# A change to a kernel

A Trainium2 kernel in raw Bass. Each change is traced through the code before it is run; then its result is given, and at the end why.

## The inputs

From the reference program:

~~~python
D_MODEL = 2048
BATCH = 1
SEQ = 256
DEPTH = 2
MIX_WIDTH = D_MODEL
N_MIXERS = 4
GROUP_WIDTH = MIX_WIDTH // N_MIXERS
FN_HEADS = 4
FN_HEAD_DIM = GROUP_WIDTH // FN_HEADS
S5_GROUP_CH = 16
S5_GROUPS = GROUP_WIDTH // S5_GROUP_CH
S5_STATE = 64
HEAD_DIM = 128
ATT_HEADS = GROUP_WIDTH // HEAD_DIM
KV_HEADS = ATT_HEADS // 2
Q_BLOCK = 128
GRID_W = 64
ROPE_THETA = 10000.0
AXIS_ROT_DIM = HEAD_DIM // 2
RW_HEAD_DIM = 64
RW_HEADS = GROUP_WIDTH // RW_HEAD_DIM
RW_DECAY_LORA = 32
RW_AICL_LORA = 32
RW_GATE_LORA = 96
RW_GN_EPS = 64e-5
PEER_HEADS = 8
PEER_KEY_DIM = 128
PEER_HALF = PEER_KEY_DIM // 2
PEER_N_KEYS = 128
PEER_EXPERTS = PEER_N_KEYS * PEER_N_KEYS
PEER_TOPK = 16
PEER_CHUNK = 128
NORM_EPS = 1e-6
COL_SIZES = (GROUP_WIDTH, GROUP_WIDTH, ATT_HEADS * HEAD_DIM, KV_HEADS * HEAD_DIM,
             KV_HEADS * HEAD_DIM, GROUP_WIDTH, GROUP_WIDTH, GROUP_WIDTH, GROUP_WIDTH)
PROJ_WIDTH = sum(COL_SIZES)
kernel_name = 'hymba_style_hybrid_encoder_peer'
~~~

The reference program's inputs, by name, type and shape:

~~~text
x: float32 [1, 256, 2048]
norm_mix: float32 [2, 2048]
w_in: float32 [2, 2048, 4096]
fourier_w: float32 [2, 512, 512]
s5_lam_re: float32 [2, 2, 32, 64]
s5_lam_im: float32 [2, 2, 32, 64]
s5_log_step: float32 [2, 2, 32]
s5_b_re: float32 [2, 2, 32, 64, 16]
s5_b_im: float32 [2, 2, 32, 64, 16]
s5_c_re: float32 [2, 2, 32, 16, 64]
s5_c_im: float32 [2, 2, 32, 16, 64]
s5_d: float32 [2, 32, 16]
s5_w_glu: float32 [2, 512, 512]
attn_q_norm: float32 [2, 128]
attn_k_norm: float32 [2, 128]
rwkv_mu: float32 [2, 4, 2, 512]
rwkv_w0: float32 [2, 2, 512]
rwkv_w1: float32 [2, 2, 512, 32]
rwkv_w2: float32 [2, 2, 32, 512]
rwkv_a0: float32 [2, 2, 512]
rwkv_a1: float32 [2, 2, 512, 32]
rwkv_a2: float32 [2, 2, 32, 512]
rwkv_g1: float32 [2, 512, 96]
rwkv_g2: float32 [2, 96, 512]
rwkv_k_k: float32 [2, 512]
rwkv_k_a: float32 [2, 512]
rwkv_r_k: float32 [2, 8, 64]
rwkv_ln_w: float32 [2, 512]
rwkv_ln_b: float32 [2, 512]
branch_norm: float32 [2, 2048]
w_out: float32 [2, 2048, 2048]
norm_ffn: float32 [2, 2048]
peer_w_query: float32 [2, 2048, 1024]
peer_sub_keys: float32 [2, 8, 2, 128, 64]
peer_u: float32 [2, 16384, 2048]
peer_v: float32 [2, 16384, 2048]
~~~

## The kernel

This version passes the check below. Parts that the changes do not touch are left out, as marked.

~~~python
import math
from contextlib import ExitStack
import numpy as np
import concourse.bass as bass
from concourse import mybir
P = 128
F32 = mybir.dt.float32
U32 = mybir.dt.uint32
ALU = mybir.AluOpType
ACT = mybir.ActivationFunctionType
AX = mybir.AxisListType
DEPTH, SEQ, D = 2, 256, 2048
TB = SEQ // P
KT = D // P
GW = 512
GT = GW // P
# ... lines 17 to 47 left out
for _name, _n in (("norm_mix", 16), ("norm_ffn", 16), ("mu", 32), ("w0", 8), ("a0", 8), ("k_k", 4), ("k_a", 4),
                  ("r_k", 4), ("ln_w", 4), ("ln_b", 4), ("branch", 16), ("s5_d", 4), ("q_norm", 1), ("k_norm", 1)):
# ... lines 50 to 53 left out
def constants(mixing):
    p = np.arange(P)[:, None]
    q = np.arange(P)[None, :]
    parts = {"ident": p == q, "ones": np.ones((P, P)), "heads": p // RH == q // RH}
# ... lines 58 to 67 left out
    sq = np.concatenate([2 * np.pi * (p + b * P) * t[None, :] / SEQ for b in range(TB)], 1).reshape(P, TB, SEQ)
    parts["dft_seq"] = np.concatenate([np.cos(sq), -np.sin(sq)], 2).reshape(P, TB * 2 * SEQ)
# ... lines 70 to 79 left out
    parts["eps"] = np.full((P, 1), NORM_EPS)
# ... lines 81 to 91 left out
    def __call__(self, instruction, sem=None, wait=True):
# ... lines 93 to 97 left out
def build(nc, t, out):
    _, where = constants(False)
    whole = ExitStack()
    with whole:
# ... lines 102 to 106 left out
        def sb(stack, name, shape, dt=F32):
            return stack.enter_context(nc.sbuf_tensor(name, shape, dt))
# ... lines 109 to 115 left out
        def c(name, a=None, b=None):
            lo, hi = where[name]
            return consts[:, lo if a is None else lo + a:hi if b is None else lo + b]
        def col(name, i=0, n=1):
            at = ROWS[name][0] + i
            return pcol[:, at:at + n]
# ... lines 122 to 134 left out
        with nc.Fori(0, DEPTH) as layer:
            rw = ExitStack()
            ycT = sb(rw, "ycT", [P, 16, SEQ])
# ... lines 138 to 141 left out
            mixers(nc, t, layer, sem, sb, ps, c, col, x, pcol, mus, mixT, rwT, ycT)
            mix.close()
            arena = sb(rw, "arena", [P, 9 * 1024])
            bank = ps(rw, "bank", [P, 8, 512])
            out_w = {"place": arena[:, 0:8192].rearrange("p (i k n) -> p i k n", i=2, k=HALF_K),
                     "in": [sem(f"out_w_in{i}") for i in range(2)], "used": sem("out_w_used")}
            rwkv(nc, t, layer, sem, sb, bank, c, col, mus, rwT, ycT, arena, out_w)
# ... lines 149 to 151 left out
            at = lambda name, shape, kb: nc.alloc_sbuf_tensor_at(name, shape, F32, offset=low + kb * KB)
            query = {"w": at("query_w", [P, WRING, KT, P], 56), "skT": at("skT", [P, PEER_H, KEYS], 4),
                     "sk": at("rt_sk", [P, PEER_H, 2, KEYS // 2], 0), "squares": at("rt_squares", [P, GW], 8),
                     "rms": sb(rw, "rms", [P, 3, TB]), "w_in": [sem(f"query_in{i}") for i in range(WRING)]}
            hT = [ycT[:, 4 * g:4 * g + 4] for g in range(4)]
            route(nc, t, layer, sem, sb, bank, c, col, x, ycT, hT, query, out_w)
# ... lines 158 to 176 left out
def mixers(nc, t, layer, sem, sb, ps, c, col, x, pcol, mus, mixT, rwT, ycT):
# ... lines 178 to 189 left out
    with ExitStack() as st:
# ... lines 191 to 211 left out
        y = ycT[:, 4:8, :]
        bank = ps(st, "pj_bank", [P, 8, 512])
# ... lines 214 to 223 left out
        S = arena[:, 0:2048].rearrange("p (h b n) -> p h b n", h=4, b=TB)
# ... lines 225 to 233 left out
        ROW_SRC = [("norm_mix", t["norm_mix"]), ("norm_ffn", t["norm_ffn"]), ("mu", t["rwkv_mu"]), ("w0", t["rwkv_w0"]),
                   ("a0", t["rwkv_a0"]), ("k_k", t["rwkv_k_k"]), ("k_a", t["rwkv_k_a"]), ("r_k", t["rwkv_r_k"]),
                   ("ln_w", t["rwkv_ln_w"]), ("ln_b", t["rwkv_ln_b"]), ("branch", t["branch_norm"]),
                   ("s5_d", t["s5_d"]), ("q_norm", t["attn_q_norm"]), ("k_norm", t["attn_k_norm"])]
        with nc.Block() as block:
# ... lines 239 to 273 left out
            def _(pe):
                mmul, tr = nc.tensor.matmul, nc.tensor.transpose
# ... lines 276 to 289 left out
                def parts(first, count):
                    for part in range(first, min(first + count, PARTS * len(PIECES))):
                        n, r = divmod(part, PARTS)
                        m, kh = divmod(r, 2)
# ... lines 294 to 297 left out
                        for k in range(8 * kh, 8 * kh + 8):
                            mm = mmul(pj_bank[:, n % 2, m * SEQ:m * SEQ + SEQ], piece[:, n % 2, k, m * P:m * P + P],
                                      hT[:, k, :], start=(m == 0 and k == 0), stop=(k == KT - 1), skip_group_check=True)
# ... lines 301 to 318 left out
                def drive(i, half):
# ... lines 320 to 322 left out
                    for j in (2 * half, 2 * half + 1):
                        for part in range(2):
                            mm = mmul(bu[:, j, part * SEQ:part * SEQ + SEQ], BT[32 * j:32 * j + 32, part, d * 4 + ct, :],
                                      mixT[32 * j:32 * j + 32, T_B + ct, :], start=(part == 0), stop=True,
                                      skip_group_check=True)
                    mm.then_inc(bu_mm, 1)
                def read_out(i, half):
# ... lines 330 to 333 left out
                    for j in (2 * half, 2 * half + 1):
                        for part in range(2):
                            mm = mmul(yb[32 * j:32 * j + 32, 0:SEQ], CT[:, part, d * 4 + ct, 32 * j:32 * j + 32],
                                      work[:, part, j * SEQ:j * SEQ + SEQ], start=(d == 0 and part == 0),
                                      stop=(d == 1 and part == 1), skip_group_check=True)
# ... lines 339 to 357 left out
                for g in range(3):
                    o = begin()
                    end(mmul(o, c("ones"), flat(qb)[:, g * 512:g * 512 + 512], start=True, stop=True))
                pe.wait_ge(tables_in, 16)
                for h_ in range(4):
                    o = begin()
                    for b in range(TB):
                        mm = mmul(o[:, b * 256:b * 256 + 256], mixT[:, T_A + h_, b * P:b * P + P], mt("dft_ch"),
                                  start=(b == 0), stop=True, skip_group_check=True)
# ... lines 367 to 369 left out
                for g in range(3):
                    o = begin()
                    end(mmul(o, mt("rot"), flat(qk)[:, g * 512:g * 512 + 512], start=True, stop=True))
# ... lines 373 to 379 left out
                for hp in range(2):
                    o = begin()
                    for e in range(2):
                        for b in range(TB):
                            for part in range(2):
                                at = (b * 2 + part) * SEQ
                                mm = mmul(o[:, e * 256:e * 256 + 256], Z[:, 2 * hp + e, b, part * P:part * P + P],
                                          mt("dft_seq", at, at + SEQ), start=(e == 0 and b == 0 and part == 0),
                                          stop=(b == 1 and part == 1), skip_group_check=True)
                    end(mm)
                pe.wait_ge(rope_ready, 1)
                for h_ in range(4):
                    o = begin()
                    for b in range(TB):
                        mm = mmul(o[:, b * 256:b * 256 + 256], qa[:, h_, b * P:b * P + P], qa[:, 4 + h_ // 2, :],
                                  start=(b == 0), stop=True, skip_group_check=True)
# ... lines 396 to 398 left out
                for mp in range(2):
                    o = begin()
                    for e in range(2):
                        for k in range(GT):
                            m = 2 * mp + e
                            mm = mmul(o[:, e * 256:e * 256 + 256], wf[:, k, m * P:m * P + P], fT[:, k, :],
                                      start=(e == 0 and k == 0), stop=(k == GT - 1), skip_group_check=True)
# ... lines 406 to 417 left out
                for mp in range(2):
                    for e in range(2):
                        m = 2 * mp + e
                        for k in range(GT):
                            mm = mmul(bank[:, 4 + mp, e * 256:e * 256 + 256], wglu[:, k, m * P:m * P + P], y[:, k, :],
                                      start=(e == 0 and k == 0), stop=(k == GT - 1), skip_group_check=True)
                    mm.then_inc(glu_mm, 1)
                pe.wait_ge(unit_out, 23)
                for hp in range(2):
                    o = begin()
                    for e in range(2):
                        h_ = 2 * hp + e
                        for k in range(TB):
                            mm = mmul(o[:, e * 256:e * 256 + 256], vt[:, k, h_ // 2, :], PT_[:, h_, k, :],
                                      start=(e == 0 and k == 0), stop=(k == 1), skip_group_check=True)
# ... lines 433 to 435 left out
            def _(act):
                do = Steps(act, act_own)
                A = nc.scalar
                for b in range(TB):
                    do(A.activation(work[:, 0:2, :].rearrange("p a n -> p (a n)"), x[:, b, :], ACT.Square,
                                    accum_out=ssq[:, b:b + 1]))
                    do(A.activation(ssq[:, 2 + b:3 + b], ssq[:, b:b + 1], ACT.Sqrt, scale=1.0 / D, bias=c("eps")), rms_ready)
# ... lines 443 to 475 left out
                for g in range(3):
                    take(flat(qa)[:, g * 512:g * 512 + 512], ACT.Sqrt, scale=1.0 / HEAD, bias=c("eps"))
# ... lines 478 to 488 left out
                for h_ in range(4):
                    for b in range(TB):
                        i = 2 * h_ + b
                        do(A.activation(Pr[:, h_, b, :], S[:, h_, b, :], ACT.Exp, scale=SCALE,
                                        bias=st8[:, 1, i:i + 1], accum_out=st8[:, 2, i:i + 1]), exps_ready, wait=False)
                for mp in range(2):
                    take(flat(ycT[:, 2 * mp:2 * mp + 2]))
# ... lines 496 to 501 left out
                for hp in range(2):
                    take(flat(ycT[:, 8 + 2 * hp:10 + 2 * hp]))
# ... lines 504 to 548 left out
            def _(dve):
                do = Steps(dve, dve_own)
                V = nc.vector
                for b in range(TB):
                    dve.wait_ge(rms_ready, b + 1)
                    do(V.reciprocal(ssq[:, 4 + b:5 + b], ssq[:, 2 + b:3 + b]))
# ... lines 555 to 564 left out
                for b in range(TB):
                    for q in range(4):
                        dve.wait_ge(hT_mm, 4 * b + q + 1)
                        do(V.tensor_tensor(hT[:, 4 * q:4 * q + 4, b * P:b * P + P],
                                           bank[:, 4 * b + q, :].rearrange("p (k s) -> p k s", k=4),
                                           col("norm_mix", 4 * q, 4).unsqueeze(2).to_broadcast([P, 4, P]), ALU.mult),
# ... lines 571 to 575 left out
                mu = col("mu", 0, 32).rearrange("p (i s g) -> p i s g", i=4, s=2)
# ... lines 577 to 609 left out
                do(V.reciprocal(v[:, 13], v[:, 13]))
# ... lines 611 to 630 left out
                def finish(i):
                    ct = order[i][0]
                    do(V.scalar_tensor_tensor(y[:, ct, :], mixT[:, T_B + ct, :], col("s5_d", ct), yb[:, 0:SEQ],
# ... lines 634 to 670 left out
                do(V.reciprocal(qa, qa))
                for i in range(6):
                    do(V.scalar_tensor_tensor(qk[:, i, :], mixT[:, T_Q + i, :], col("q_norm" if i < 4 else "k_norm"),
# ... lines 674 to 684 left out
                do(V.reciprocal(st8[:, 3], st8[:, 2]))
                p8 = Pr.rearrange("p h b n -> p (h b) n")
                do(V.tensor_tensor(p8, p8, st8[:, 3].unsqueeze(2).to_broadcast([P, 8, SEQ]), ALU.mult), prob_ready)
                for i in range(GT):
                    token_shift(nc, do, col, mus, rwT, ycT[:, 12 + i, :], 3, i)
                dve.wait_ge(glu_out, 2)
                do(V.tensor_tensor(flat(y), flat(y), sig, ALU.mult))
def token_shift(nc, do, col, mus, rwT, dst, kind, i):
    V, src = nc.vector, rwT[:, 4 * kind + i, :]
    do(V.tensor_scalar(dst, src, mus[:, 4 * kind + i:4 * kind + i + 1], None, ALU.mult))
    do(V.scalar_tensor_tensor(dst[:, 1:], src[:, :-1], col("mu", 8 * kind + i), dst[:, 1:], ALU.mult, ALU.add))
    do(V.scalar_tensor_tensor(dst[:, :-1], src[:, 1:], col("mu", 8 * kind + 4 + i), dst[:, :-1], ALU.mult, ALU.add))
OUT_PIECES = [(n, kh) for kh in range(2) for n in range(4)]
# ... lines 698 to 700 left out
def out_piece(nc, t, layer, out_w, engine, i):
    n, kh = OUT_PIECES[i]
    engine.dma_start(out_w["place"][:, i % 2], t["w_out"][layer][kh * HALF_K * P:(kh + 1) * HALF_K * P, n * GW:(n + 1) * GW]
                     .rearrange("(k p) n -> p k n", p=P)).then_inc(out_w["in"][i % 2], 16)
def out_products(nc, out_w, bank, pe, ycT, i, first, last):
    n, kh = OUT_PIECES[i]
    if first == 0:
        pe.wait_ge(out_w["in"][i % 2], 16 * (i // 2 + 1))
    for j in range(first, last):
        b, k = divmod(j, HALF_K)
        mm = nc.tensor.matmul(bank[:, out_bank(n) + b, :], ycT[:, kh * HALF_K + k, b * P:b * P + P], out_w["place"][:, i % 2, k, :],
                              start=(kh == 0 and k == 0), stop=(kh == 1 and k == HALF_K - 1), skip_group_check=True)
    if last == TB * HALF_K:
        mm.then_inc(out_w["used"], 1)
def rwkv(nc, t, layer, sem, sb, bank, c, col, mus, rwT, ycT, arena, out_w):
    both = lambda *names: [f"{n}{d}" for n in names for d in range(2)]
    PE_EV = (["trV"] + both("pa", "pc", "nn") + ["trA"] + both("vp", "sq2") + ["trB", "trK"]
             + both("sq4", "w2", "w4", "sq8", "w8", "x", "no", "z", "qy", "gh"))
    ACT_EV = ["trV", "trA"] + both("vp", "sq2") + ["trB", "trK"] + both("sq4", "sq8", "x", "no", "gh")
    DVE_EV = both("pa", "pc", "nn", "w2", "w4", "w8", "z", "qy", "gh")
# ... lines 721 to 723 left out
    up_mm, up_out, kq_ready, kq_mm, root_out, prepared = [sem("rw_" + n) for n in ("up_mm", "up_out", "kq", "kq_mm",
                                                                                  "kk_root", "prepared")]
    pe_ev, act_ev, dve_ev = sem("rw_pe"), sem("rw_act"), sem("rw_dve")
    state_mm, out_mm, state_ready, y_ready = sem("rw_state_mm"), sem("rw_out_mm"), sem("rw_state"), sem("rw_y_ready")
    norm_sq, norm_mm, norm_root = sem("rw_norm_sq"), sem("rw_norm_mm"), sem("rw_norm_root")
    stat_mm, root_ready, sqd_ready = sem("rw_stat_mm"), sem("rw_root"), sem("rw_sqd")
    dve_own, act_own, sq_d_ready = sem("rw_dve_own"), sem("rw_act_own"), sem("rw_sq_d")
    Q = 2 * GT
    with ExitStack() as st:
        w1 = sb(st, "rw_w1", [P, GT, P])
        g1 = sb(st, "rw_g1", [P, GT, 96])
        w2 = sb(st, "rw_w2", [P, GW])
        g2 = sb(st, "rw_g2", [96, GW])
        low = sb(st, "rw_low", [P, SEQ])
        lowg = sb(st, "rw_lowg", [96, SEQ])
        zs = ycT[:, 12:16, :]
# ... lines 740 to 753 stand in the diff
        R = sb(st, "rw_r", [P, 2, 4, P])
        mats = {n: arena[:, 1024 * i:1024 * i + 1024].rearrange("p (d j k) -> p d j k", d=2, j=4)
                for i, n in enumerate(("NT", "NTo", "Rb", "Aak", "Rk", "N", "N2T", "N2", "W"))}
        mats["N4T"], mats["N4"], mats["N8"] = mats["NT"], mats["N"], mats["N2T"]
        Yo = mats["N2"]
        Bt = sb(st, "rw_bt", [P, 2, TB, P])
        Kt = sb(st, "rw_kt", [P, 2, TB, P])
        Vt = sb(st, "rw_vt", [P, TB, P])
        G = sb(st, "rw_G", [P, NCH, Q, RH])
        QT = sb(st, "rw_QT", [P, Q, SEQ])
        yin = sb(st, "rw_yin", [P, GT, SEQ])
        bonus = sb(st, "rw_bonus", [P, GT, SEQ])
        gt = sb(st, "rw_gt", [P, GT, SEQ])
        S = arena[:, 8192:9216].rearrange("p (d q k) -> p d q k", d=2, q=Q)
        sq_d, rstd_d = spare, kq
# ... lines 769 to 773 left out
        with nc.Block() as block:
# ... lines 775 to 789 left out
                        sp.wait_ge(out_w["used"], i - 1)
                    out_piece(nc, t, layer, out_w, sp, i)
            @block.tensor
            def _(pe):
                mmul, tr = nc.tensor.matmul, nc.tensor.transpose
                pe.wait_ge(w_in, 80)
                for k in range(GT):
                    mmul(bank[:, 0, 0:SEQ], w1[:, k, :], zs[:, k, :], start=(k == 0), stop=(k == GT - 1))
                for k in range(GT):
                    mm = mmul(bank[0:96, 1, 0:SEQ], g1[:, k, :], zs[:, k, :], start=(k == 0), stop=(k == GT - 1))
                mm.then_inc(low_mm, 1)
                def head_sums(i, which):
                    pe.wait_ge(kq_ready, 2 * i + which + 1)
                    mmul(bank[:, 6 + which, 0:SEQ], c("heads"), kq[:], start=True, stop=True).then_inc(kq_mm, 1)
                pe.wait_ge(low_out, 3)
# ... lines 805 to 816 stand in the diff
                    for u in range(4):
# ... lines 818 to 824 stand in the diff
                    AR = ARs[:, i % 2]
                    dve = lambda name: pe.wait_ge(dve_ev, at(DVE_EV, i, name))
                    act = lambda name: pe.wait_ge(act_ev, at(ACT_EV, i, name))
                    ev = lambda mm: mm.then_inc(pe_ev, 1)
                    last = i == GT - 1
                    pe.wait_ge(prepared, i + 1)
                    for b in range(TB):
                        mm = tr(bank[:, 6, b * P:b * P + P], sv[:, b * P:b * P + P], c("ident"))
                    ev(mm)
                    if i:
                        pe.wait_ge(dve_ev, at(DVE_EV, i - 1, "gh1"))
                        pe.wait_ge(act_ev, at(ACT_EV, i - 1, "gh1"))
                    def pairs(d, left, banks):
                        for b in range(TB):
                            for e in range(2):
                                r = slice(RH * e, RH * e + RH)
                                mm = mmul(bank[:, banks[e], b * 256:b * 256 + 256], left[r, d, b * P:b * P + P],
                                          AR[r, d, b, :, :].rearrange("p a s -> p (a s)"), start=(b == 0), stop=True,
                                          skip_group_check=True)
                        ev(mm)
                    def product(d, b, left, right):
                        for j in range(4):
                            mm = mmul(bank[:, b, j * P:j * P + P], left[:, d, j, :], right[:, d, j, :],
                                      start=(j == 0), stop=True, skip_group_check=True)
                        return mm
                    pairs(0, BH, (0, 1))
                    pairs(1, BH, (2, 3))
                    pairs(0, KH, (4, 5))
                    dve("pa0")
                    pairs(1, KH, (0, 1))
                    for d in range(2):
                        dve(("pa1", "pc0")[d])
                        for b in range(TB):
                            for e in range(2):
                                r = slice(RH * e, RH * e + RH)
                                mm = mmul(bank[:, 2 + 2 * d + e, b * P:b * P + P], AR[r, d, b, 0, :], BH[r, d, b * P:b * P + P],
                                          start=(b == 0), stop=True, skip_group_check=True)
# ... lines 862 to 870 left out
                    for d in range(2):
                        for j in range(4):
                            e, b = divmod(j, 2)
                            mm = mmul(bank[:, d, j * RH:j * RH + RH], mats["Aak"][:, d, j, :],
                                      Vt[:, b, e * RH:e * RH + RH], start=(j == 0), stop=True, skip_group_check=True)
                        ev(mm)
                    for d in range(2):
                        dve(f"nn{d}")
                        product(d, 2 + 2 * d, mats["N"], mats["NT"])
                        ev(product(d, 3 + 2 * d, mats["NT"], mats["N"]))
                    turn("trB", 6, lambda d, b: BTc[:, d, b * P:b * P + P])
                    act("trA")
                    turn("trK", 7, lambda d, b: KTc[:, d, b * P:b * P + P])
                    for d in range(2):
                        act(f"sq2{d}")
                        product(d, 2 * d, mats["N2"], mats["N2T"])
# ... lines 887 to 895 stand in the diff
                        ev(product(d, d, mats["N4"], mats["W"]))
                    for d in range(2):
                        ev(product(d, 2 + d, mats["N4T"], mats["N4"]))
                    for d in range(2):
                        act(f"sq8{d}")
                        dve(f"w4{d}")
                        ev(product(d, 4 + d, mats["N8"], mats["W"]))
                    for d in range(2):
                        dve(f"w8{d}")
                        ev(product(d, d, mats["W"], R))
                    for d in range(2):
                        act(f"x{d}")
                        ev(product(d, 2 + d, mats["NTo"], R))
                    for d in range(2):
                        act(f"no{d}")
# ... lines 911 to 913 left out
                    for d in range(2):
                        dve(f"z{d}")
                        for b in range(TB):
                            for e in range(2):
                                j, rows = 2 * e + b, slice(RH * e, RH * e + RH)
                                mmul(bank[rows, d, b * P:b * P + P], R[:, d, j, RH:P], mats["Rb"][:, d, j, :],
                                     start=(b == 0), stop=True, skip_group_check=True)
                                mmul(bank[rows, d, 256 + b * P:384 + b * P], R[:, d, j, 0:RH], mats["Rb"][:, d, j, :],
                                     start=False, stop=False, skip_group_check=True)
                                mm = mmul(bank[rows, d, 256 + b * P:384 + b * P], Vt[:, b, e * RH:e * RH + RH],
                                          mats["Rk"][:, d, j, :], start=False, stop=True, skip_group_check=True)
                        ev(mm)
                    act("trK")
                    for d in range(2):
# ... lines 928 to 930 left out
                        for b in range(TB):
                            for e in range(2):
                                rows = slice(RH * e, RH * e + RH)
                                for step in ("G", "H: U", "H: V"):
                                    for q in range(CPB):
                                        j, k = 2 * e + b, slice(CH * q, CH * q + CH)
                                        o = bank[rows, 2 + q, b * P:b * P + P]
                                        if step == "G":
                                            mmul(o[:, 0:RH], R[k, d, j, RH:P], Bt[k, d, b, rows], start=(b == 0), stop=True,
                                                 skip_group_check=True)
                                        elif step == "H: U":
                                            mmul(o[:, RH:P], Bt[k, d, b, rows], R[k, d, j, 0:RH], start=False, stop=False,
                                                 skip_group_check=True)
                                        else:
                                            mm = mmul(o[:, RH:P], Kt[k, d, b, rows], Vt[k, b, rows], start=False, stop=True,
                                                      skip_group_check=True)
# ... lines 947 to 949 left out
                for n in range(NCH):
                    pe.wait_ge(state_ready, n + 1)
                    if n < NCH - 1:
                        for q in range(Q):
                            for e in range(2):
                                r = slice(RH * e, RH * e + RH)
                                mm = mmul(bank[r, 4 + n % 2, q * RH:q * RH + RH], G[r, n, q, :], S[r, n % 2, q, :],
                                          start=(q == 0), stop=True, skip_group_check=True)
                        mm.then_inc(state_mm, 1)
                    for q in range(Q):
# ... lines 960 to 962 left out
                        for e in range(2):
                            r = slice(RH * e, RH * e + RH)
                            mm = mmul(bank[r, 2 * d + i // 2, at_:at_ + CH], S[r, n % 2, q, :], QT[r, q, ch * CH:ch * CH + CH],
                                      start=(n == 0 and i % 2 == 0), stop=True, skip_group_check=True)
                    mm.then_inc(out_mm, 1)
                wo = lambda i, first, last: out_products(nc, out_w, bank, pe, ycT, i, first, last)
                wo(0, 0, 3)
                pe.wait_ge(y_ready, 1)
                for g in range(2):
                    mm = mmul(bank[:, 4 + g, :], c("heads"), flat(yin[:])[:, g * 512:g * 512 + 512], start=True, stop=True)
# ... lines 973 to 975 left out
                for g in range(2):
                    mm = mmul(bank[:, 4 + g, :], c("heads"), sqd[:, g * 512:g * 512 + 512], start=True, stop=True)
# ... lines 978 to 981 left out
                for k in range(GT):
                    mm = mmul(bank[:, 4, 0:SEQ], c("ones"), sq_d[:, k, :], start=(k == 0), stop=(k == GT - 1))
# ... lines 984 to 987 left out
            def _(act):
# ... lines 989 to 993 left out
                do(A.activation(lowg[:], bank[0:96, 1, 0:SEQ], ACT.Sigmoid), low_out)
                def kk_root(i):
                    act.wait_ge(kq_mm, 2 * i + 1)
                    do(A.activation(kk[:], bank[:, 6, 0:SEQ], ACT.Sqrt, bias=c("eps_kk")), root_out)
                for i in range(GT):
                    act.wait_ge(up_mm, i + 1)
                    for d in range(2):
                        do(A.activation(decay(i)[:, d], bank[:, d, 0:SEQ], ACT.Sigmoid, bias=col("w0", 4 * d + i)), up_out, wait=False)
                        do(A.activation(rate(i)[:, d], bank[:, 2 + d, 0:SEQ].rearrange("p (n k) -> p n k", n=4), ACT.Sigmoid,
                                        bias=col("a0", 4 * d + i)), up_out, wait=False)
                    do(A.copy(gt[:, i, :], bank[:, 4, 0:SEQ]), up_out, wait=False)
                    if i in (0, GT - 1):
                        q2 = QT[:, 0:2] if i == 0 else QT[:, 2:]
                        q2 = q2.rearrange("p q s -> p (q s)")
                        act.wait_ge(up_out, 5 if i == 0 else 21)
# ... lines 1009 to 1019 stand in the diff
                    pe("trV")
                    do(A.copy(flat(Vt[:]), bank[:, 6, 0:256]), act_ev, wait=False)
                    pe("trA")
                    src = bank[:, 7, :].rearrange("p (d b e k) -> p d b e k", d=2, b=TB, e=2)
                    dst = R[:, :, :, RH:P].rearrange("p d (e b) k -> p d b e k", e=2)
                    do(A.copy(dst[:, 0], src[:, 0]), wait=False)
                    do(A.copy(dst[:, 1], src[:, 1]), act_ev, wait=False)
                    for d in range(2):
                        pe(f"vp{d}")
                        do(A.copy(R[:, d, :, 0:RH], bank[:, d, 0:256].rearrange("p (j k) -> p j k", j=4)), act_ev, wait=False)
                    for d in range(2):
                        pe(f"sq2{d}")
                        do(A.copy(jk(mats["N2T"], d), bank[:, 2 + 2 * d, :]), wait=False)
                        do(A.copy(jk(mats["N2"], d), bank[:, 3 + 2 * d, :]), act_ev, wait=False)
                    pe("trB")
                    do(A.copy(Bt[:].rearrange("p d b k -> p (d b k)"), bank[:, 6, :]), act_ev, wait=False)
                    pe("trK")
                    do(A.copy(Kt[:].rearrange("p d b k -> p (d b k)"), bank[:, 7, :]), act_ev, wait=False)
                    for d in range(2):
                        pe(f"sq4{d}")
                        do(A.copy(jk(mats["N4T"], d), bank[:, 2 * d, :]), wait=False)
# ... lines 1041 to 1046 stand in the diff
                            do(A.copy(jk(dst, d), bank[:, b0 + d, :]), act_ev, wait=False)
                    for d in range(2):
                        act.wait_ge(dve_ev, at(DVE_EV, i, f"gh{d}"))
                        dst = H[:, ::-1, 2 * i + d, :] if d else H[:, :, 2 * i + d, :]
                        src = bank[:, 2:6, 0:256].rearrange("p q (b n) -> p b q n", b=TB)[:, :, :, RH:P]
                        do(A.copy(dst.rearrange("p (b q) k -> p b q k", b=TB), src), act_ev, wait=False)
                act.wait_ge(stat_mm, 2)
                do(A.activation(sqd, bank[:, 4:6, :].rearrange("p b n -> p (b n)"), ACT.Sqrt, scale=1.0 / RH,
                                bias=c("eps_gn")), root_ready)
                act.wait_ge(stat_mm, 3)
                do(A.activation(rstd_d[:], bank[:, 4, 0:SEQ], ACT.Sqrt, scale=1.0 / GW, bias=c("eps")), root_ready)
            @block.vector
            def _(dve):
                do = Steps(dve, dve_own)
                V = nc.vector
                shift = lambda dst, kind, i: token_shift(nc, do, col, mus, rwT, dst, kind, i)
                do(V.tensor_scalar(keep[:], col("k_a", 0, 4), -1.0, 1.0, ALU.mult, ALU.add), wait=False)
                do(V.memset(D1[:], 0.0))
                do(V.memset(Pe[:], 1.0))
# ... lines 1066 to 1070 left out
                def prepare_1(i):
                    shift(sr[:], 0, i)
                    shift(sk[:], 1, i)
                    shift(sv[:], 2, i)
                    do(V.scalar_tensor_tensor(kq[:], sk[:], col("k_k", i), sk[:], ALU.mult, ALU.mult))
                    do(V.tensor_scalar(kq[:], kq[:], col("k_k", i), None, ALU.mult), kq_ready)
                def prepare_3(i):
                    if i == 0:
                        dve.wait_ge(up_out, 5)
                    do(V.tensor_scalar(n64(kd[:]), rate(i), col("k_a", i), keep[:, i:i + 1], ALU.mult, ALU.add))
                    do(V.tensor_tensor(kd[:], kd[:], on2(sk[:]), ALU.mult))
                    dve.wait_ge(root_out, i + 1)
                    do(V.tensor_tensor(kq[:], kd[:, 0, :], kd[:, 1, :], ALU.add), wait=False)
                    do(V.reciprocal(kk[:], kk[:]))
                    do(V.scalar_tensor_tensor(kq[:], sr[:], col("r_k", i), kq[:], ALU.mult, ALU.mult), kq_ready, wait=False)
                    do(V.scalar_tensor_tensor(kk[:], sk[:], col("k_k", i), kk[:], ALU.mult, ALU.mult))
                    do(V.tensor_tensor(n64(kb[:]), rate(i), n64(on2(kk[:])), ALU.mult))
                def prepare_2(i):
# ... lines 1089 to 1091 left out
                    for d in range(2):
                        s0 = CH - 1 if d else 0
                        do(V.tensor_copy(D1[:, d, s0::CH], dec[:, d, s0::CH]), wait=(d == 1))
# ... lines 1095 to 1097 left out
                    for d in range(2):
                        o = slice(None, None, -1) if d else slice(None)
                        do(V.tensor_tensor_scan(Pc[:, d, o], dec[:, d, o], D1[:, d, o], 0.0, ALU.mult, ALU.add), wait=(d == 1))
                    do(V.reciprocal(IP[:], Pc[:]), wait=False)
                    do(V.tensor_copy(n32(Pe[:, 0, :])[:, :, 1:], n32(Pc[:, 0, :])[:, :, :-1]), wait=False)
                    do(V.tensor_copy(n32(Pe[:, 1, :])[:, :, :-1], n32(Pc[:, 1, :])[:, :, 1:]), wait=False)
                    do(V.tensor_copy(pend[:, 0, :], Pc[:, 0, CH - 1::CH]), wait=False)
                    do(V.tensor_copy(pend[:, 1, :], Pc[:, 1, 0::CH]))
                def prepare_4(i):
                    AR = ARs[:, i % 2]
                    for d in range(2):
                        do(V.scalar_tensor_tensor(AR[:, d, :, 0, :], s2(Pe[:, d, :]), -1.0, s2(kk[:]), ALU.mult, ALU.mult),
                           wait=False)
                        do(V.tensor_tensor(AR[:, d, :, 1, :], s2(Pc[:, d, :]), s2(sr[:]), ALU.mult), wait=False)
                    do(V.tensor_tensor(KH[:], kd[:], IP[:], ALU.mult), wait=False)
                    do(V.tensor_tensor(BH[:], kb[:], IP[:], ALU.mult), wait=False)
                def prepare_5(i):
                    nn = lambda a: n32(flat(a[:]))
                    do(V.tensor_tensor(nn(wend), nn(IP), flat(pend[:]).unsqueeze(2).to_broadcast([P, 16, CH]), ALU.mult))
                    do(V.tensor_tensor(BTc[:], kb[:], wend[:], ALU.mult), wait=False)
                    do(V.tensor_tensor(KTc[:], kd[:], wend[:], ALU.mult), wait=False)
# ... lines 1119 to 1134 stand in the diff
                    m4 = lambda m: c(m).unsqueeze(1).unsqueeze(1).to_broadcast([P, 2, TB, P])
                    eb = lambda a, d: a[:, d].rearrange("p (e b) k -> p e b k", e=2)
                    def masked(d, b0, half, dst, mask, sem=None, wait=True):
                        src = bank[:, b0:b0 + 2, 256 * 0:512].rearrange("p e (b k) -> p e b k", b=TB)
                        do(V.tensor_tensor(eb(mats[dst], d), src[:, :, :, P * half:P * half + P], m4(mask), ALU.mult), sem,
                           wait=wait)
                    for name, d, b0 in (("pa", 0, 0), ("pa", 1, 2), ("pc", 0, 4), ("pc", 1, 0)):
                        w = "UL"[d]
                        pe(f"{name}{d}")
                        if name == "pa":
                            masked(d, b0, 1, "Rb", "m32" + w + "i", wait=False)
                            masked(d, b0, 0, "NT", "m16" + w, wait=False)
                            masked(d, b0, 0, "NTo", "mX" + w, dve_ev)
                            do(V.tensor_tensor(mats["W"][:, d], mats["NT"][:, d],
                                               c("ident").unsqueeze(1).to_broadcast([P, 4, P]), ALU.add), wait=False)
                        else:
                            masked(d, b0, 0, "Aak", "m32" + w, wait=False)
                            masked(d, b0, 1, "Rk", "m32" + w + "i", dve_ev, wait=False)
                    for d in range(2):
                        pe(f"nn{d}")
                        src = bank[:, 2 + 2 * d:4 + 2 * d, 0:256].rearrange("p e (b k) -> p e b k", b=TB)
                        do(V.tensor_tensor(eb(mats["N"], d), src, m4("m16" + "LU"[d]), ALU.mult), dve_ev, wait=(d == 1))
                    for d in range(2):
                        do(V.tensor_tensor(diag[:, d], c("ident64").unsqueeze(1).to_broadcast([P, NCH, RH]),
                                           pend[:, d, :].unsqueeze(2).to_broadcast([P, NCH, RH]), ALU.mult), wait=(d == 1))
                    def grow(name):
                        for d in range(2):
                            pe(f"{name}{d}")
                            do(V.tensor_tensor(jk(mats["W"], d), bank[:, (0 if name == "w4" else 4) + d, :],
                                               jk(mats["W"], d), ALU.add), dve_ev, wait=False)
                    more = i < GT - 1
# ... lines 1166 to 1181 stand in the diff
                           wait=False)
                        if d == 0:
                            do(V.tensor_copy(yin[:, i, :], bank[:, d, 256:512]), dve_ev)
                        else:
                            do(V.tensor_tensor(yin[:, i, :], bank[:, d, 256:512], yin[:, i, :], ALU.add), dve_ev)
                    if more:
                        prepare_5(i + 1)
                    for d in range(2):
                        pe(f"gh{d}")
                        dst = G[:, ::-1, 2 * i + d, :] if d else G[:, :, 2 * i + d, :]
                        src = bank[:, 2:6, 0:256].rearrange("p q (b n) -> p b q n", b=TB)[:, :, :, 0:RH]
                        do(V.tensor_tensor(dst.rearrange("p (b q) k -> p b q k", b=TB), src,
                                           diag[:, d].rearrange("p (b q) k -> p b q k", b=TB), ALU.add), dve_ev, wait=False)
                do(V.memset(S[:, 0], 0.0), state_ready)
                dve.wait_ge(act_ev, at(ACT_EV, GT - 1, "gh1"))
# ... lines 1197 to 1211 left out
                do(V.reciprocal(sqd, sqd))
                do(V.tensor_tensor(dlt, dlt, sqd, ALU.mult))
                for i in range(GT):
                    y = dlt[:, i * SEQ:i * SEQ + SEQ]
                    do(V.tensor_scalar(y, y, col("ln_w", i), col("ln_b", i), ALU.mult, ALU.add))
                do(V.tensor_tensor(dlt, dlt, flat(bonus[:]), ALU.add))
                do(V.tensor_tensor(flat(ycT[:, 12:16, :]), dlt, flat(gt[:]), ALU.mult))
                do(V.tensor_tensor(sq_d[:], ycT[:, 12:16, :], ycT[:, 12:16, :], ALU.mult), sq_d_ready)
                dve.wait_ge(root_ready, 2)
                do(V.reciprocal(rstd_d[:], rstd_d[:]))
                for k in range(12, KT):
                    do(V.scalar_tensor_tensor(ycT[:, k, :], ycT[:, k, :], col("branch", k), rstd_d[:], ALU.mult, ALU.mult),
# ... lines 1224 to 1227 left out
def query_products(nc, query, bank, hT, h, first, last):
    for k in range(first, last):
        mm = nc.tensor.matmul(bank[:, h % 2, 0:SEQ], query["w"][:, h % WRING, k, :], hT[k // 4][:, k % 4, :], start=(k == 0),
                              stop=(k == KT - 1), skip_group_check=True)
    return mm
def route(nc, t, layer, sem, sb, bank, c, col, x, ycT, hT, query, out_w):
# ... lines 1234 to 1237 left out
    with ExitStack() as st:
        sk, skT, rms, squares = query["sk"], query["skT"], query["rms"], query["squares"]
        ssq = sb(st, "rt_ssq", [P, 2, 4])
        with nc.Block() as block:
            @block.sync
            def _(sp):
                sp.dma_start(sk[:], t["peer_sub_keys"][layer].rearrange("h e k d -> k h e d")).then_inc(small_in, 16)
# ... lines 1245 to 1250 left out
            def _(pe):
# ... lines 1252 to 1259 left out
                for i in range(EARLY, len(OUT_PIECES)):
                    if i == len(OUT_PIECES) - 2:
                        pe.wait_ge(small_in, 16)
                        pe.wait_ge(x_added, 2)
                        for h in range(PEER_H):
                            mm = tr(bank[:, 6 + h // 4, h % 4 * P:h % 4 * P + P], sk[:, h].rearrange("p e d -> p (e d)"),
# ... lines 1266 to 1271 left out
                    out_products(nc, out_w, bank, pe, ycT, i, 0, TB * HALF_K)
# ... lines 1273 to 1280 left out
            def _(act):
                do = Steps(act, act_own)
                A = nc.scalar
                for g in range(4):
# ... lines 1285 to 1288 left out
                    for b in range(TB):
                        act.wait_ge(x_added, 2 * g + b + 1)
                        do(A.activation(squares[:], x[:, b, g * GW:(g + 1) * GW], ACT.Square,
                                        accum_out=ssq[:, b, g:g + 1]), sums_ready)
                act.wait_ge(sum_ready, 1)
                do(A.activation(rms[:, 1], rms[:, 0], ACT.Sqrt, scale=1.0 / D, bias=c("eps")), rms_ready)
            @block.vector
            def _(dve):
                do = Steps(dve, dve_own)
                V = nc.vector
                def turned(g):
                    dve.wait_ge(turn_mm, g + 1)
                    a = 6 if g == 3 else out_bank(g)
                    do(V.tensor_tensor(hT[g].rearrange("p k (b s) -> p b k s", b=TB),
                                       bank[:, a:a + 2, :].rearrange("p b (k s) -> p b k s", k=4),
                                       col("norm_ffn", 4 * g, 4).unsqueeze(1).unsqueeze(3).to_broadcast([P, TB, 4, P]),
                                       ALU.mult), hT_ready)
                for g in range(4):
# ... lines 1307 to 1310 left out
                    for b in range(TB):
                        xs = x[:, b, g * GW:(g + 1) * GW]
# ... lines 1313 to 1318 left out
                do(V.reciprocal(rms[:, 2], rms[:, 1]))
def served(j):
    return BEFORE + max(j - FIRST + 1, 0) * 9 // 10
def experts(nc, t, layer, sem, sb, bank, c, x, hT, query, W, low, layer_base, row_in):
# ... lines 1323 to 1333 left out
    with ExitStack() as st:
        at = lambda name, shape, kb, dt=F32: nc.alloc_sbuf_tensor_at(name, shape, dt, offset=int(low + kb * 1024))
# ... lines 1336 to 1353 left out
        over = lambda name, shape, kb, dt=F32: nc.alloc_sbuf_tensor_at(name, shape, dt, offset=int(scratch + kb * 1024))
# ... lines 1355 to 1368 left out
        with nc.Block() as block:
# ... lines 1370 to 1413 left out
            def _(pe):
                mmul, tr = nc.tensor.matmul, nc.tensor.transpose
                def scores(h):
# ... lines 1417 to 1419 left out
                    for b in range(TB):
                        for e in range(2):
                            r = slice(64 * e, 64 * e + 64)
                            mm = mmul(bank[:, 2 + e, b * P:b * P + P], qT[r, h % 2, b * P:b * P + P],
                                      query["skT"][r, h, :], start=(b == 0), stop=True, skip_group_check=True)
# ... lines 1425 to 1436 left out
                def tile(j):
# ... lines 1438 to 1443 left out
                    for k in range(KT):
                        if j == 0 and k % 4 == 0:
                            pe.wait_ge(h_scaled, k // 4 + 1)
                        mm = mmul(o, ring[:, j % SLOTS, k * P:k * P + P], hT[k // 4][:, k % 4, 0:DENSE], start=(k == 0),
                                  stop=(k == KT - 1))
                    mm.then_inc(tile_mm, 1)
                def gates(g):
# ... lines 1451 to 1453 left out
                    for i in range(GROUP):
                        mm = mmul(bank[:, G_BANKS[g % len(G_BANKS)], i * KEYS:i * KEYS + KEYS], hot2[:, g % 2, i, :],
                                  hot1[:, g % 2, i, :], start=(i == 0), stop=True, skip_group_check=True)
# ... lines 1457 to 1468 left out
                def fold(s, n):
# ... lines 1470 to 1477 left out
                    mmul(bank[r, 6 + n % 2, :], c("fold"), sums[:, n * GW:n * GW + GW], start=True, stop=True)\
# ... lines 1479 to 1499 left out
                for j in range(TILES):
# ... lines 1501 to 1508 left out
                    for m in range(KT):
# ... lines 1510 to 1512 left out
                        mm = mmul(bank[:, at_, lo:lo + DENSE], ring[:, i % SLOTS, m * P:m * P + P], W[:, j, :],
                                  start=(j == 0 and m % 3 == 0), stop=(j == TILES - 1), skip_group_check=True)
# ... lines 1515 to 1531 left out
            def _(act):
                A = nc.scalar
                def scores_out(h):
                    act.wait_ge(score_mm, h + 1)
                    for b in range(TB):
                        A.activation(score[:, b * PEER_H + h], bank[:, 2:4, b * P:b * P + P], ACT.Copy,
                                     scale=query["rms"][:, 2, b:b + 1]).then_inc(score_out, 1)
# ... lines 1539 to 1563 left out
                def widened(s, g):
# ... lines 1565 to 1567 left out
                    A.copy(h_wide[:, g * GW:g * GW + GW], bank[:, 6 + g % 2, :]).then_inc(wide_out, 1)
# ... lines 1569 to 1607 left out
            def _(dve):
# ... lines 1609 to 1639 left out
                def share(b):
# ... lines 1641 to 1643 left out
                    do(V.reciprocal(total[:, b, 1], total[:, b, 0]))
# ... lines 1645 to 1670 left out
                def serve(n):
# ... lines 1672 to 1681 left out
                    if table == 0:
                        V.tensor_tensor_reduce(out=row, in0=row, in1=h_wide[:], scale=1.0, scalar=0.0, op0=ALU.mult,
# ... lines 1684 to 1693 left out
                def fold_add(s, n):
                    dve.wait_ge(fold_mm, 4 * s + n + 1)
                    xs = x[own(s), 1, n * GW:n * GW + GW]
# ... lines 1697 to 1747 left out
                for n in range(2 * 4):
# ... lines 1749 to 1751 left out
                    xs = x[0:count, b, g * GW:g * GW + GW]
# ... lines 1753 to 1773 left out
~~~

## The check

Each version is built for the chip and then run in the instruction-level simulator with its race detector on. The run must end, and the outputs must be finite and agree with the reference within bounds. A version can fail by a data race, a semaphore race, a deadlock, NaN or inf, wrong values, a read of memory that it has not written, or a refusal by the build. The simulator fills memory that was never written with NaN and refuses most reads of bytes that still belong to an earlier tile.

## Change 1, to the kernel above

~~~diff
--- before.py
+++ after.py
@@ -740,14 +740,17 @@
         spare = sb(st, "rw_diag", [P, GT, SEQ])
         H = sb(st, "rw_H", [P, NCH, Q, RH])
         h_flat = H[:].rearrange("p n q k -> p (n q k)")
-        sq = h_flat[:, 0:3072].rearrange("p (k s) -> p k s", k=12)
-        rstd = h_flat[:, 3072:3840].rearrange("p (g s) -> p g s", g=3)
         diag = spare[:].rearrange("p a s -> p (a s)").rearrange("p (d n k) -> p d n k", d=2, n=NCH)
         keep = sb(st, "rw_keep", [P, GT])
-        sr, sk, sv, kk = [sb(st, f"rw_{n}", [P, SEQ]) for n in ("sr", "sk", "sv", "kkn")]
+        shifted = sb(st, "rw_shifted", [P, 3, SEQ])
+        sr, sk, sv = [shifted[:, n, :] for n in range(3)]
+        rstd = shifted
+        kk = sb(st, "rw_kkn", [P, SEQ])
         kq = sb(st, "rw_kq", [P, SEQ])
-        kd, kb, Pc, IP, Pe, D1, BH, KH, wend, BTc = [sb(st, f"rw_{n}", [P, 2, SEQ]) for n in
-                                                     ("kd", "kb", "pc", "ip", "pe", "d1", "bh", "kh", "wend", "btc")]
+        steps = sb(st, "rw_steps", [P, 12, SEQ])
+        kd, kb, Pc, IP, Pe, D1 = [steps[:, 2 * n:2 * n + 2, :] for n in range(6)]
+        sq = steps
+        BH, KH, wend, BTc = [sb(st, f"rw_{n}", [P, 2, SEQ]) for n in ("bh", "kh", "wend", "btc")]
         KTc = sb(st, "rw_ktc", [P, 2, SEQ])
         pend = sb(st, "rw_pend", [P, 2, NCH])
         ARs = sb(st, "rw_ar", [P, 2, 2, TB, 2, P])
@@ -805,12 +808,6 @@
                 pe.wait_ge(up_in, 80)
                 for i in range(GT):
                     if i == 1:
-                        pe.wait_ge(norm_sq, 1)
-                        for g in range(3):
-                            for k in range(4):
-                                mm = mmul(bank[:, 5 + g // 2 * 2, g % 2 * 256:g % 2 * 256 + 256], c("ones"), sq[:, 4 * g + k, :],
-                                          start=(g % 2 == 0 and k == 0), stop=(k == 3), skip_group_check=True)
-                        mm.then_inc(norm_mm, 1)
                         head_sums(0, 0)
                     if i:
                         pe.wait_ge(up_out, 5 * i + (i > 1))
@@ -818,7 +815,6 @@
                         mmul(bank[:, u, 0:SEQ], w2[32 * u:32 * u + 32, i * P:i * P + P], low[32 * u:32 * u + 32, :],
                              start=True, stop=True)
                     mmul(bank[:, 4, 0:SEQ], g2[:, i * P:i * P + P], lowg[:], start=True, stop=True).then_inc(up_mm, 1)
-                pe.wait_ge(norm_root, 2)
                 head_sums(0, 1)
                 pe.wait_ge(up_out, 21)
                 for i in range(GT):
@@ -887,9 +883,16 @@
                         ev(product(d, 2 * d + 1, mats["N2T"], mats["N2"]))
                     for d in range(2):
                         ev(product(d, 4 + d, mats["N2"], mats["W"]))
+                    act("trK")
                     if not last:
-                        act("trK")
                         head_sums(i + 1, 0)
+                    else:
+                        pe.wait_ge(norm_sq, 1)
+                        for g in range(3):
+                            for k in range(4):
+                                mm = mmul(bank[:, 6 + g // 2, g % 2 * 256:g % 2 * 256 + 256], c("ones"), sq[:, 4 * g + k, :],
+                                          start=(g % 2 == 0 and k == 0), stop=(k == 3), skip_group_check=True)
+                        mm.then_inc(norm_mm, 1)
                     for d in range(2):
                         act(f"sq4{d}")
                         dve(f"w2{d}")
@@ -1009,11 +1012,6 @@
                         do(A.activation(q2, q2, ACT.Exp, scale=-math.exp(-0.5)), up_out, wait=False)
                     if i == 0:
                         kk_root(0)
-                        act.wait_ge(norm_mm, 1)
-                        for a, b in ((0, 5), (2, 7)):
-                            n = 2 if a == 0 else 1
-                            do(A.activation(rstd[:, a:a + n].rearrange("p g s -> p (g s)"), bank[:, b, 0:n * SEQ], ACT.Sqrt,
-                                            scale=1.0 / GW, bias=c("eps")), norm_root)
                 for i in range(GT):
                     pe = lambda name: act.wait_ge(pe_ev, at(PE_EV, i, name))
                     jk = lambda a, d: a[:, d].rearrange("p j k -> p (j k)")
@@ -1041,6 +1039,12 @@
                         do(A.copy(jk(mats["N4"], d), bank[:, 2 * d + 1, :]), act_ev, wait=False)
                     if i < GT - 1:
                         kk_root(i + 1)
+                    else:
+                        act.wait_ge(norm_mm, 1)
+                        for a, b in ((0, 6), (2, 7)):
+                            n = 2 if a == 0 else 1
+                            do(A.activation(rstd[:, a:a + n].rearrange("p g s -> p (g s)"), bank[:, b, 0:n * SEQ], ACT.Sqrt,
+                                            scale=1.0 / GW, bias=c("eps")), norm_root, wait=False)
                     for name, dst, b0 in (("sq8", mats["N8"], 2), ("x", R, 0), ("no", Yo, 2)):
                         for d in range(2):
                             pe(f"{name}{d}")
@@ -1119,16 +1123,10 @@
                     dve.wait_ge(kq_mm, 2 * i + 2)
                     do(V.tensor_tensor(bonus[:, i, :], bank[:, 7, 0:SEQ], sv[:], ALU.mult), prepared)
                 prepare_1(0)
-                do(V.tensor_tensor(sq, ycT[:, 0:12, :], ycT[:, 0:12, :], ALU.mult), norm_sq)
                 prepare_3(0)
                 prepare_2(0)
                 prepare_4(0)
                 prepare_5(0)
-                dve.wait_ge(norm_root, 2)
-                do(V.reciprocal(rstd, rstd))
-                for k in range(12):
-                    do(V.scalar_tensor_tensor(ycT[:, k, :], ycT[:, k, :], col("branch", k), rstd[:, k // 4, :],
-                                              ALU.mult, ALU.mult), wait=(k == 11))
                 for i in range(GT):
                     AR = ARs[:, i % 2]
                     pe = lambda name: dve.wait_ge(pe_ev, at(PE_EV, i, name))
@@ -1166,16 +1164,25 @@
                     if more:
                         prepare_1(i + 1)
                         prepare_2(i + 1)
+                    else:
+                        do(V.tensor_tensor(sq[:], ycT[:, 0:12, :], ycT[:, 0:12, :], ALU.mult), norm_sq, wait=False)
                     grow("w2")
                     grow("w4")
                     grow("w8")
                     if more:
                         prepare_3(i + 1)
+                    else:
+                        dve.wait_ge(norm_root, 2)
+                        do(V.reciprocal(rstd[:], rstd[:]))
                     for d in range(2):
                         pe(f"z{d}")
                         do(V.tensor_tensor(jk(R, d), bank[:, 4 + d, :], jk(R, d), ALU.add), dve_ev, wait=False)
                     if more:
                         prepare_4(i + 1)
+                    else:
+                        for k in range(12):
+                            do(V.scalar_tensor_tensor(ycT[:, k, :], ycT[:, k, :], col("branch", k), rstd[:, k // 4, :],
+                                                      ALU.mult, ALU.mult), wait=(k == 11))
                     for d in range(2):
                         pe(f"qy{d}")
                         do(V.tensor_tensor(s2(QT[:, 2 * i + d, :]), s2(bank[:, d, 0:SEQ]), AR[:, d, :, 1, :], ALU.add),
~~~

### Trace

1. Hunks in order.
- Allocation: `sq` and `rstd` leave `H`. `sr, sk, sv` become views of `shifted` [P,3,SEQ], which is also `rstd`. `kd, kb, Pc, IP, Pe, D1` become views of `steps` [P,12,SEQ], which is also `sq`.
- PE prologue: the norm products (banks 5 and 7, `norm_sq`, `norm_mm`) go, and `pe.wait_ge(norm_root, 2)` goes.
- PE loop: `act("trK")` becomes unconditional. On the last trip the norm products go to banks 6 and 7.
- ACT prologue: the norm square roots go. ACT loop: they return on i=3, after the sq4 copies, reading banks 6 and 7.
- DVE prologue: square, reciprocal and scaling of `ycT[:, 0:12]` go. DVE loop: they return on i=3, before `grow("w2")`, after `grow("w8")` and after z.

2. Space and shapes. Old: three [P,SEQ] plus six [P,2,SEQ], 15·SEQ floats. New: 3·SEQ + 12·SEQ, the same 15 KiB per partition. `steps[:, 2n:2n+2, :]` for n=5 ends at 12. Each pair view is contiguous, so `flat(a[:])` on `IP` still merges, as does `rstd[:, 0:2]` rearranged to 512 columns. Views are sliced again as `D1[:, d, s0::CH]` and `Pc[:, d, o]`; the same kinds of index already appear on `dec`, which is a view.

3. Is any value in `steps` live when the square overwrites it? The write is `V.tensor_tensor(sq[:], ycT[:, 0:12, :], ...)` on i=3. The last users of `kd`, `kb`, `IP`, `Pc`, `Pe` are `prepare_4(3)` and `prepare_5(3)`, both issued on trip i=2, because `more` is 2 < 3. `prepare_5(3)` ends with the bonus multiply, `prepared`, with the default wait, and trip 3 then runs several waited DVE operations. PE reads `KH`, `BH`, `BTc`, `KTc`, all still separate tensors. The qy step reads `AR`, and diag reads `pend`, also separate. ACT's printed reads and writes name none of the six. Closed.

4. `D1` relies on zeros outside its chunk starts and `Pe` on ones at the edges. Are those lost for a later trip? On i=0,1,2 nothing overwrites them. On i=3 they are destroyed, but layer 1 reenters `rwkv` and runs `V.memset(D1[:], 0.0)` and `V.memset(Pe[:], 1.0)` before preparation. Closed.

5. `shifted` is overwritten by ACT on i=3. DVE's last reads: `sk` in `prepare_3(3)`, `sr` in `prepare_4(3)`, `sv` in the bonus of `prepare_5(3)`. PE's last read is the pair of `tr(... sv ...)` for trV, i=3. ACT waits `norm_mm` ≥ 1, which PE raises on its last norm matmul, later than trV in PE order; the Trainium skill's TensorE page has MATMULs start and complete in program order. PE also passed `norm_sq` ≥ 1, raised by a DVE instruction after those waited reads. Both readers precede ACT's write.

6. Banks 6 and 7 on i=3. Bank 6 held trV and then trB; bank 7 held the bonus sums, trA and then trK. ACT copies trB before trK, and `act("trK")` waits for the latter's event before the first norm matmul. The bonus read of bank 7 by DVE is covered by `pe.wait_ge(prepared, i + 1)`, value 4. Banks 0 to 3 (sq4) and 4 to 5 (w2) are untouched. So no ACT read overlaps the writes in either bank.

7. Accumulation flags. g=0: bank 6 columns 0:256, start on k=0. g=1: bank 6 columns 256:512, start never true; the bits were cleared by g=0 and its columns are disjoint, so its first product overwrites. g=2: bank 7 (2//2=1), columns 0:256, start on k=0. g=0 is finished before g=1 starts. This is the first of the idioms that the Trainium skill's PSUM page gives for groups sharing a bank. ACT reads (0,6) with n=2, 512 columns, and (2,7) with n=1, 256 columns. Indices agree.

8. Deadlock on i=3? PE: trB, trK, sq4 products, w2 products, wait ACT trK, wait `norm_sq` 1, products, `norm_mm`. ACT reaches trK after sq2, which needs only products PE has issued. DVE reaches the square after nn and diag; it does not wait for w2 first. ACT next does the sq4 copies, waits `norm_mm`, gives `norm_root` 1 and 2, then waits sq8. DVE does w2, w4, w8 and then `dve.wait_ge(norm_root, 2)`. w8 needs ACT's sq8, which lies after the roots and not behind anything of DVE's reciprocal. z follows. PE's wait for z comes after its x and no products. No cycle.

9. Counts. `norm_sq` gets 1, `norm_mm` 1, `norm_root` 2 from two activations; each is waited once at its final value, by one engine. `kq_mm`, `kq_ready` and `up_out` are unchanged: five per prologue trip plus one Exp after i=0 and one after the last. `act("trK")` adds only a wait; the event order in `ACT_EV` stands.

10. What did the removed waits protect? `pe.wait_ge(norm_root, 2)` came before `head_sums(0, 1)`, which writes bank 7; ACT formerly read bank 7 for the root. That read is gone, so bank 7 has no earlier user in the prologue. Bank 6 holds `head_sums(0, 0)`, read by `kk_root(0)`; trV for i=0 overwrites it only after `prepared` 1, which follows DVE's wait on `root_out` 1. The DVE prologue wait guarded only the moved reciprocal. `kk_root(0)` still finds `kq_mm` 1, since `head_sums(0, 0)` at PE's i=1 needs only `kq_ready` 1 from `prepare_1(0)`.

11. DVE ordering of the moved work. The square has wait=False. The scaling later writes `ycT[:, 0:12]`, which the square reads; between them is `norm_root` 2, behind `norm_mm`, behind `norm_sq`, so the square has completed. The reciprocal of `rstd` is in place, and it takes the default wait before the scalings read it. That meets the Trainium skill's warning that a same-engine read after a write needs a semaphore. The twelve scalings write disjoint rows.

12. Who reads `ycT[:, 0:12]` afterwards? The first printed reader is `wo(0, 0, 3)`, rows 0 to 2, after the state loop. PE has by then waited `state_ready` 1, raised by the memset of `S`. DVE issues it after the k=11 scaling, which is waited on, and after qy and gh. So the products see scaled rows. Rows 8 to 11 are read for kh=1, later still. `zs` is rows 12 to 15, disjoint. In those products, bank reuse of 6 or 7 also follows ACT's root reads through `norm_root`.

13. `H` now has no early content. Its first printed writes are ACT's gh copies from i=0, which cover the `[:, RH:P]` halves for each q; no printed read of `H` precedes them. The aliases in lines 754 to 773 and the tail 1197 to 1211 are left out; nothing printed places another name on `steps` or `shifted`.

14. Weighing. No fault was found. The riskiest new access is ACT's write of `rstd` over `sr, sk, sv` while PE and DVE used them; `act.wait_ge(norm_mm, 1)`, behind `pe.wait_ge(norm_sq, 1)`, closes it. Next is the norm write into banks 6 and 7, closed by the unconditional `act("trK")`. The forecast is that the version passes, with the left-out alias lines as the remaining doubt.

Verdict before the run: it passes the check (chance of passing: 88 in 100).

### Result

The version passed the check. It also gave the right result on a Trainium2 chip.

## Why change 1 passed

A near version failed with a data race:

~~~text
RaceCondition: Single-core race (core 0)
READ(rw_shifted) without proper synchronization with prior op WRITE(rw_shifted) which is DVE instruction #624, but this READ is only synchronized with DVE instructions through #623.
Prior Instruction I-4453 : DVE Reciprocal wait:S[rw_norm_root]>=2 out=[dt.float32@rw_shifted_set:[[768, 128], [1, 768]]] in=[dt.float32@rw_shifted_set:[[768, 128], [1, 768]]]  update:S[rw_dve_own]++1
[cut]
~~~

From that version to this one:

~~~diff
--- before.py
+++ after.py
@@ -1174,5 +1174,5 @@
                     else:
                         dve.wait_ge(norm_root, 2)
-                        do(V.reciprocal(rstd[:], rstd[:]), wait=False)
+                        do(V.reciprocal(rstd[:], rstd[:]))
                     for d in range(2):
                         pe(f"z{d}")
~~~

The change moves the branch norm into the last head trip, so `rstd[:]`, now the tensor `rw_shifted`, is inverted in place and read by twelve `scalar_tensor_tensor` scalings on the same engine. Queue order is not enough for that: the Trainium skill's VectorE page says a read after a write on one engine needs a semaphore. The default wait of `do(V.reciprocal(rstd[:], rstd[:]))` supplies it. The body of `Steps` is left out, but the near version shows the effect.

There the only difference is `wait=False` on that line. The checker names the prior write as I-4453, `DVE Reciprocal`, DVE instruction #624 on `rw_shifted`, and a read synchronized only through #623. The reader is cut from the message; likely it is the first scaling, k=0. The two z additions between them carry `wait=False` too, and `pe(f"z{d}")` waits on PE's events, so neither orders the reciprocal.

The other reuses hold as well. `act("trK")` frees banks 6 and 7. `act.wait_ge(norm_mm, 1)` puts the old reads of `sr`, `sk` and `sv` before the root's write.

The near version on a chip is not run. The same page measured that one intervening DVE operation removes the stale read, and two z additions intervene, so harm there is unclear.

The trace in hindsight. Step 11 decided it: it names the default wait on the in-place reciprocal as what the scalings rely on, the very wait whose loss the near run reports. Steps 3 to 6 close the other reuses.

Step 13 is false in "The aliases in lines 754 to 773 ... are left out". Only 769 to 773 are left out there; 754 to 768, from `R = sb(...)` to `sq_d, rstd_d = spare, kq`, are printed and place nothing on `steps` or `shifted`.

Step 14 ranks ACT's write of `rstd` as riskiest; the known break was at step 11's access. The pass settles for the checker the doubt over the left-out aliases and the tail 1197 to 1211.

To carry over. When a norm computed in place is moved between other work on VectorE, check that its reciprocal is waited on before the scalings read it; intervening VectorE operations with `wait=False` do not order it for the checker.
